# Start-up conditioning phase: layout of the modulation products in PSUM, their copies to SBUF, and the order of the two first norms on VectorE

A Trainium2 kernel in raw Bass, reviewed for correctness before it was run.

## The reference

~~~python
import jax, jax.numpy as jnp
from jax import lax
import numpy as np
D_MODEL = 1024
BATCH = 1
SEQ = 512
DEPTH = 2
GRID_W = 64
CTX_LEN = 256
EXPAND = 2
D_INNER = EXPAND * D_MODEL
HG_HEAD_DIM = 128
HG_HEADS = D_INNER // HG_HEAD_DIM
HG_STREAMS = 5
FT_GROUPS = 8
FT_GROUP_DIM = D_INNER // FT_GROUPS
CHUNK = 64
N_MIXERS = 2
N_HGRN = (DEPTH + 1) // 2
N_FOURIER = DEPTH // 2
EPS = 1e-6
def rms_norm(x, g):
    xf = x.astype(jnp.float32)
    var = jnp.mean(xf * xf, axis=-1, keepdims=True)
    return (xf * lax.rsqrt(var + EPS)).astype(x.dtype) * g
def adaln(cvec, w, b):
    m = jax.nn.silu(cvec) @ w + b
    return jnp.split(m, 3, axis=-1)
def chunk_scan(q, k, v, g, s0):
    B, H, N, Dk = q.shape
    Dv = v.shape[-1]
    nc = N // CHUNK
    def to_chunks(a):
        a = a.astype(jnp.float32).reshape(B, H, nc, CHUNK, a.shape[-1])
        return jnp.moveaxis(a, 2, 0)
    causal = jnp.tril(jnp.ones((CHUNK, CHUNK), dtype=bool))[:, :, None]
    def step(S, inp):
        qc, kc, vc, gc = inp
        b = jnp.cumsum(gc, axis=-2)
        diff = b[..., :, None, :] - b[..., None, :, :]
        decay = jnp.exp(jnp.where(causal, diff, -jnp.inf))
        scores = jnp.einsum('bhtc,bhtsc,bhsc->bhts', qc, decay, kc)
        o = (jnp.einsum('bhts,bhsv->bhtv', scores, vc)
             + jnp.einsum('bhtc,bhcv->bhtv', qc * jnp.exp(b), S))
        b_last = b[..., -1:, :]
        S_new = (jnp.exp(b_last)[..., 0, :, None] * S
                 + jnp.einsum('bhsc,bhsv->bhcv', kc * jnp.exp(b_last - b), vc))
        return S_new, o
    S_fin, o = lax.scan(step, s0, (to_chunks(q), to_chunks(k), to_chunks(v), to_chunks(g)))
    o = jnp.moveaxis(o, 0, 2).reshape(B, H, N, Dv)
    return o, S_fin
def hgrn_lower_bound(logits, j):
    p = jax.nn.softmax(logits.astype(jnp.float32), axis=0)
    return jnp.cumsum(p, axis=0)[j]
def hgrn_project(h, w_in, lb):
    B, N, _ = h.shape
    p = (h @ w_in).reshape(B, N, HG_STREAMS, HG_HEADS, HG_HEAD_DIM)
    p = jnp.transpose(p, (2, 0, 3, 1, 4))
    q = jax.nn.silu(p[0])
    lbh = lb.reshape(2, 1, HG_HEADS, 1, HG_HEAD_DIM)
    f = lbh + (1.0 - lbh) * jax.nn.sigmoid(p[1:3].astype(jnp.float32))
    return q, 1.0 - f, jnp.log(f), p[3], p[4]
def hgrn_readout(o, z, norm_g, w_out):
    y = rms_norm(o, norm_g).astype(z.dtype) * jax.nn.silu(z)
    B, H, N, d = y.shape
    return jnp.transpose(y, (0, 2, 1, 3)).reshape(B, N, H * d) @ w_out
def hgrn_mixer(h_ctx, h_lat, w_in, lb, norm_g, w_out, ctx_out):
    qc, kc, gc, vc, zc = hgrn_project(h_ctx, w_in, lb)
    ql, kl, gl, vl, zl = hgrn_project(h_lat, w_in, lb)
    B = h_lat.shape[0]
    s0 = jnp.zeros((B, HG_HEADS, HG_HEAD_DIM, HG_HEAD_DIM), jnp.float32)
    flip = lambda a: jnp.flip(a, axis=2)
    o_cf, s_cf = chunk_scan(qc, kc[0], vc, gc[0], s0)
    o_cb, s_cb = chunk_scan(flip(qc), flip(kc[1]), flip(vc), flip(gc[1]), s0)
    o_lf, _ = chunk_scan(ql, kl[0], vl, gl[0], s_cf)
    o_lb, _ = chunk_scan(flip(ql), flip(kl[1]), flip(vl), flip(gl[1]), s_cb)
    y_lat = hgrn_readout(o_lf + flip(o_lb), zl, norm_g, w_out)
    y_ctx = hgrn_readout(o_cf + flip(o_cb), zc, norm_g, w_out) if ctx_out else None
    return y_lat, y_ctx
def fourier_mixer(h, w_in, w_out):
    B, N, _ = h.shape
    u, z = jnp.split(h @ w_in, 2, axis=-1)
    ug = u.astype(jnp.float32).reshape(B, N, FT_GROUPS, FT_GROUP_DIM)
    y = jnp.fft.fft2(ug, axes=(1, 3), norm='ortho').real.reshape(B, N, D_INNER)
    return (y.astype(h.dtype) * jax.nn.silu(z)) @ w_out
def first_inputs(seed: int = 0) -> dict:
    key = jax.random.key(seed)
    ks = jax.random.split(key, 14)
    D, E = D_MODEL, D_INNER
    nrm = jax.random.normal
    return {
        'x': nrm(ks[0], (BATCH, SEQ, D), jnp.float32),
        'c': nrm(ks[1], (BATCH, D), jnp.float32),
        'ctx': nrm(ks[2], (BATCH, CTX_LEN, D), jnp.float32),
        'c_ctx': nrm(ks[3], (D,), jnp.float32),
        'ada_w': nrm(ks[4], (DEPTH, D, 3 * D), jnp.float32) * (0.5 * D ** -0.5),
        'ada_b': nrm(ks[5], (DEPTH, 3 * D), jnp.float32) * 0.01,
        'norm_g': 1.0 + 0.05 * nrm(ks[6], (DEPTH, D), jnp.float32),
        'hg_w_in': nrm(ks[7], (N_HGRN, D, HG_STREAMS * E), jnp.float32) * D ** -0.5,
        'hg_lb_logits': 0.5 * nrm(ks[8], (N_HGRN + 1, 2, E), jnp.float32),
        'hg_norm_g': 1.0 + 0.05 * nrm(ks[9], (N_HGRN, HG_HEAD_DIM), jnp.float32),
        'hg_w_out': nrm(ks[10], (N_HGRN, E, D), jnp.float32) * E ** -0.5,
        'ft_w_in': nrm(ks[11], (N_FOURIER, D, 2 * E), jnp.float32) * D ** -0.5,
        'ft_w_out': nrm(ks[12], (N_FOURIER, E, D), jnp.float32) * E ** -0.5,
        'final_g': 1.0 + 0.05 * nrm(ks[13], (D,), jnp.float32),
    }
def first_block(x, c, ctx, c_ctx, ada_w, ada_b, norm_g, hg_w_in, hg_lb_logits, hg_norm_g,
              hg_w_out, ft_w_in, ft_w_out, final_g):
    x_lat, x_ctx = x, ctx
    for i in range(DEPTH):
        ctx_out = i < DEPTH - 1
        j = i // N_MIXERS
        sh_l, sc_l, gt_l = adaln(c, ada_w[i], ada_b[i])
        h_lat = rms_norm(x_lat, norm_g[i]) * (1.0 + sc_l[:, None]) + sh_l[:, None]
        if i % N_MIXERS == 0:
            sh_c, sc_c, gt_c = adaln(c_ctx, ada_w[i], ada_b[i])
            h_ctx = rms_norm(x_ctx, norm_g[i]) * (1.0 + sc_c) + sh_c
            lb = hgrn_lower_bound(hg_lb_logits, j)
            y_lat, y_ctx = hgrn_mixer(h_ctx, h_lat, hg_w_in[j], lb, hg_norm_g[j], hg_w_out[j], ctx_out)
        else:
            y_lat = fourier_mixer(h_lat, ft_w_in[j], ft_w_out[j])
            if ctx_out:
                sh_c, sc_c, gt_c = adaln(c_ctx, ada_w[i], ada_b[i])
                h_ctx = rms_norm(x_ctx, norm_g[i]) * (1.0 + sc_c) + sh_c
                y_ctx = fourier_mixer(h_ctx, ft_w_in[j], ft_w_out[j])
        x_lat = x_lat + gt_l[:, None] * y_lat
        if ctx_out:
            x_ctx = x_ctx + gt_c * y_ctx
    return rms_norm(x_lat, final_g)
DEPTH_2 = 1
N_META = 16
D_RNN = 1024
N_RNN_HEADS = 4
RNN_HEAD_DIM = D_RNN // N_RNN_HEADS
RNN_CONV_WIDTH = 4
RG_LRU_C = 8.0
D_CONV = 1024
CONV_WIDTH = 31
D_FF = 2816
FFN_RESIDUAL_WEIGHT = 0.5
IN_SIZES = (D_RNN, D_RNN, D_CONV, D_CONV, D_MODEL, D_MODEL)
IN_TOTAL = sum(IN_SIZES)
IN_SPLITS = tuple(int(v) for v in np.cumsum(IN_SIZES)[:-1])
def rmsnorm(x, g):
    xf = x.astype(jnp.float32)
    y = xf * lax.rsqrt(jnp.mean(xf * xf, axis=-1, keepdims=True) + EPS)
    return (y * g.astype(jnp.float32)).astype(x.dtype)
def layernorm(x, g, b):
    xf = x.astype(jnp.float32)
    mu = jnp.mean(xf, axis=-1, keepdims=True)
    var = jnp.mean(jnp.square(xf - mu), axis=-1, keepdims=True)
    y = (xf - mu) * lax.rsqrt(var + EPS)
    return (y * g.astype(jnp.float32) + b.astype(jnp.float32)).astype(x.dtype)
def swiglu_ffn(h, w_gu, w_down):
    gate, up = jnp.split(h @ w_gu, 2, axis=-1)
    return (jax.nn.silu(gate) * up) @ w_down
def causal_depthwise_conv(x, w, b):
    k_width, channels = w.shape
    out = lax.conv_general_dilated(
        x, w[:, None, :].astype(x.dtype), window_strides=(1,), padding=((k_width - 1, 0),),
        dimension_numbers=("NWC", "WIO", "NWC"), feature_group_count=channels)
    return out + b
def rg_lru(x, w_a, b_a, w_x, b_x, lam):
    bsz, t_len, _ = x.shape
    xb = x.reshape(bsz, t_len, N_RNN_HEADS, RNN_HEAD_DIM)
    r = jax.nn.sigmoid((jnp.einsum("bthi,hij->bthj", xb, w_a).reshape(bsz, t_len, D_RNN) + b_a).astype(jnp.float32))
    i = jax.nn.sigmoid((jnp.einsum("bthi,hij->bthj", xb, w_x).reshape(bsz, t_len, D_RNN) + b_x).astype(jnp.float32))
    log_a = -RG_LRU_C * r * jax.nn.softplus(-lam.astype(jnp.float32))
    a = jnp.exp(log_a)
    u = jnp.sqrt(-jnp.expm1(2.0 * log_a)) * (i * x.astype(jnp.float32))
    def combine(left, right):
        a_l, h_l = left
        a_r, h_r = right
        return a_l * a_r, a_r * h_l + h_r
    _, h = lax.associative_scan(combine, (a, u), axis=1)
    return h.astype(x.dtype)
def token_mixer(h, w_in, b_in, rnn_conv_w, rnn_conv_b, rg_w_a, rg_b_a, rg_w_x, rg_b_x, rg_lambda,
                rnn_w_proj, conv_dw_w, conv_dw_b, conv_ln_g, conv_ln_b, conv_w_proj, conv_b_proj, w_out):
    proj = h @ w_in + b_in
    x_rnn, y_rnn, glu_v, glu_g, gate_a, gate_b = jnp.split(proj, IN_SPLITS, axis=-1)
    xr = causal_depthwise_conv(x_rnn, rnn_conv_w, rnn_conv_b)
    xr = rg_lru(xr, rg_w_a, rg_b_a, rg_w_x, rg_b_x, rg_lambda)
    y_a = (xr * jax.nn.gelu(y_rnn)) @ rnn_w_proj
    v = glu_v * jax.nn.sigmoid(glu_g)
    v = causal_depthwise_conv(v, conv_dw_w, conv_dw_b)
    v = jax.nn.silu(layernorm(v, conv_ln_g, conv_ln_b))
    y_b = v @ conv_w_proj + conv_b_proj
    merged = jax.nn.sigmoid(gate_a) * y_a + jax.nn.sigmoid(gate_b) * y_b
    return merged @ w_out
def second_inputs(seed: int = 0) -> dict:
    key = jax.random.key(seed)
    ks = iter(jax.random.split(key, 40))
    L = DEPTH_2
    f32 = jnp.float32
    def nrm(shape, fan_in):
        return jax.random.normal(next(ks), shape, f32) * (fan_in ** -0.5)
    def gain(shape):
        return 1.0 + 0.02 * jax.random.normal(next(ks), shape, f32)
    def bias(shape):
        return 0.01 * jax.random.normal(next(ks), shape, f32)
    x = jax.random.normal(next(ks), (BATCH, SEQ, D_MODEL), f32)
    meta_tokens = jax.random.normal(next(ks), (N_META, D_MODEL), f32)
    u = jax.random.uniform(next(ks), (L, D_RNN), f32, minval=0.9, maxval=0.999)
    s = u ** (1.0 / RG_LRU_C)
    rg_lambda = jnp.log(s) - jnp.log1p(-s)
    return {
        "x": x,
        "meta_tokens": meta_tokens,
        "ffn1_norm": gain((L, D_MODEL)),
        "ffn1_w_gu": nrm((L, D_MODEL, 2 * D_FF), D_MODEL),
        "ffn1_w_down": nrm((L, D_FF, D_MODEL), D_FF),
        "mix_norm": gain((L, D_MODEL)),
        "w_in": nrm((L, D_MODEL, IN_TOTAL), D_MODEL),
        "b_in": bias((L, IN_TOTAL)),
        "rnn_conv_w": nrm((L, RNN_CONV_WIDTH, D_RNN), RNN_CONV_WIDTH),
        "rnn_conv_b": bias((L, D_RNN)),
        "rg_w_a": nrm((L, N_RNN_HEADS, RNN_HEAD_DIM, RNN_HEAD_DIM), RNN_HEAD_DIM),
        "rg_b_a": bias((L, D_RNN)),
        "rg_w_x": nrm((L, N_RNN_HEADS, RNN_HEAD_DIM, RNN_HEAD_DIM), RNN_HEAD_DIM),
        "rg_b_x": bias((L, D_RNN)),
        "rg_lambda": rg_lambda,
        "rnn_w_proj": nrm((L, D_RNN, D_MODEL), D_RNN),
        "conv_dw_w": nrm((L, CONV_WIDTH, D_CONV), CONV_WIDTH),
        "conv_dw_b": bias((L, D_CONV)),
        "conv_ln_g": gain((L, D_CONV)),
        "conv_ln_b": bias((L, D_CONV)),
        "conv_w_proj": nrm((L, D_CONV, D_MODEL), D_CONV),
        "conv_b_proj": bias((L, D_MODEL)),
        "w_out": nrm((L, D_MODEL, D_MODEL), D_MODEL),
        "ffn2_norm": gain((L, D_MODEL)),
        "ffn2_w_gu": nrm((L, D_MODEL, 2 * D_FF), D_MODEL),
        "ffn2_w_down": nrm((L, D_FF, D_MODEL), D_FF),
        "final_norm": gain((D_MODEL,)),
    }
def second_block(x, meta_tokens, ffn1_norm, ffn1_w_gu, ffn1_w_down, mix_norm, w_in, b_in,
              rnn_conv_w, rnn_conv_b, rg_w_a, rg_b_a, rg_w_x, rg_b_x, rg_lambda, rnn_w_proj,
              conv_dw_w, conv_dw_b, conv_ln_g, conv_ln_b, conv_w_proj, conv_b_proj, w_out,
              ffn2_norm, ffn2_w_gu, ffn2_w_down, final_norm):
    bsz = x.shape[0]
    meta = jnp.broadcast_to(meta_tokens.astype(x.dtype)[None], (bsz, N_META, x.shape[-1]))
    h = jnp.concatenate([meta, x], axis=1)
    for l in range(DEPTH_2):
        h = h + FFN_RESIDUAL_WEIGHT * swiglu_ffn(rmsnorm(h, ffn1_norm[l]), ffn1_w_gu[l], ffn1_w_down[l])
        h = h + token_mixer(rmsnorm(h, mix_norm[l]), w_in[l], b_in[l], rnn_conv_w[l], rnn_conv_b[l],
                            rg_w_a[l], rg_b_a[l], rg_w_x[l], rg_b_x[l], rg_lambda[l], rnn_w_proj[l],
                            conv_dw_w[l], conv_dw_b[l], conv_ln_g[l], conv_ln_b[l], conv_w_proj[l],
                            conv_b_proj[l], w_out[l])
        h = h + FFN_RESIDUAL_WEIGHT * swiglu_ffn(rmsnorm(h, ffn2_norm[l]), ffn2_w_gu[l], ffn2_w_down[l])
    return rmsnorm(h, final_norm)[:, N_META:, :]
def setup_inputs(seed=0):
    out = dict(first_inputs(seed))
    for name, value in second_inputs(seed + 1).items():
        if name != "x":
            out[name + "_2"] = value
    return out
def reference(
    x, c, ctx, c_ctx, ada_w, ada_b, norm_g, hg_w_in, hg_lb_logits, hg_norm_g, hg_w_out, ft_w_in,
    ft_w_out, final_g, meta_tokens_2, ffn1_norm_2, ffn1_w_gu_2, ffn1_w_down_2, mix_norm_2,
    w_in_2, b_in_2, rnn_conv_w_2, rnn_conv_b_2, rg_w_a_2, rg_b_a_2, rg_w_x_2, rg_b_x_2,
    rg_lambda_2, rnn_w_proj_2, conv_dw_w_2, conv_dw_b_2, conv_ln_g_2, conv_ln_b_2,
    conv_w_proj_2, conv_b_proj_2, w_out_2, ffn2_norm_2, ffn2_w_gu_2, ffn2_w_down_2,
    final_norm_2,
):
    x = first_block(
        x, c, ctx, c_ctx, ada_w, ada_b, norm_g, hg_w_in, hg_lb_logits, hg_norm_g, hg_w_out,
        ft_w_in, ft_w_out, final_g,
    )
    return second_block(
        x, meta_tokens_2, ffn1_norm_2, ffn1_w_gu_2, ffn1_w_down_2, mix_norm_2, w_in_2, b_in_2,
        rnn_conv_w_2, rnn_conv_b_2, rg_w_a_2, rg_b_a_2, rg_w_x_2, rg_b_x_2, rg_lambda_2,
        rnn_w_proj_2, conv_dw_w_2, conv_dw_b_2, conv_ln_g_2, conv_ln_b_2, conv_w_proj_2,
        conv_b_proj_2, w_out_2, ffn2_norm_2, ffn2_w_gu_2, ffn2_w_down_2, final_norm_2,
    )
_drawn_inputs = setup_inputs
def setup_inputs(seed=0):
    import zlib
    import numpy as np
    out = dict(_drawn_inputs(seed))
    spreads = {}
    factors = {'ctx': 7.924,
     'c_ctx': 8.0,
     'ada_b': 4.779,
     'norm_g': 3.14,
     'hg_lb_logits': 6.511,
     'hg_norm_g': 4.358,
     'ffn1_norm_2': 6.461,
     'mix_norm_2': 6.388,
     'b_in_2': 9.824,
     'rnn_conv_b_2': 12.127,
     'rg_b_a_2': 61.123,
     'rg_b_x_2': 49.451,
     'conv_dw_b_2': 64.0,
     'conv_ln_g_2': 61.368,
     'conv_ln_b_2': 200.0,
     'conv_b_proj_2': 200.0,
     'ffn2_norm_2': 21.987,
     'final_norm_2': 21.067}
    for name, (base, spread) in spreads.items():
        noise = np.random.default_rng([zlib.crc32(name.encode()), seed]).standard_normal(out[name].shape)
        drawn = base * np.exp(spread * noise) if base else spread * noise
        out[name] = __import__('jax').numpy.asarray(drawn.astype(out[name].dtype))
    for name, factor in factors.items():
        out[name] = (out[name] * factor).astype(out[name].dtype)
    return out
~~~

## The kernel before

This version passed the check below.

Parts that the change does not touch are left out, as marked.

~~~python
from contextlib import ExitStack
import numpy as np
import concourse.bass as bass
from concourse import mybir
F32 = mybir.dt.float32
F32R = mybir.dt.float32r
I32 = mybir.dt.int32
ALU = mybir.AluOpType
ACT = mybir.ActivationFunctionType
ds = bass.ds
P = 128
D = 1024
KD = D // P
E = 2048
HEADS = E // P
T = 512
TT = T // P
TC = 256
CT = TC // P
TA = TC + T
AT = TA // P
GROUPS = 8
META = 16
TM = META + T
HALF = TM // 2
DFF = 2816
FT = DFF // P
FF_GROUPS = (8, 8, 6)
IN_HALVES = ("f2c",)
LAG = 4
DW = 31
RW = 4
EARLY = 4
Z_BANK = 2
BLOCKS_TO_FT = HEADS * 6 + 2 * KD
BLOCKS_TO_OUT = BLOCKS_TO_FT + 4 * GROUPS
OUT_ORDER = [BLOCKS_TO_OUT + 2 * m + n for n in range(2) for m in range(EARLY)]
LATE = 2
EPS = 1e-6
LEVELS = 7
BLK = KD * P
BF = 258
HALF_T = T // 2
FOLD = TT // 2
# ... lines 45 to 49 left out
VEC = {}
# ... lines 51 to 54 left out
NVEC = _at
PER = {"head": 18 + 2 * (KD - 1), "mix": 74}
WIDE = (0, 1, 2, 3, 4, 5, 7, 8, 10, 11, 12, 13)
RG_A, RG_X = 6, 9
YA_BANK = (0, 2, 4, 5)
ORDER = ((0, 1, 2, 3, 4), (1, 0, 5, 4, 3))
# ... lines 61 to 78 left out
class Region:
# ... lines 80 to 86 left out
    def over(self):
        return Region(self.nc, self.at)
def woven(t, at, size, n, first):
    wide = t.shape[2]
    step = n + (wide if first == 0 else -wide)
# ... lines 92 to 101 left out
def program(nc, wts, ada_in, gate_in, x_in, ctx_in, meta_in, vec_in, mask_in, ident_in, dft_in, chan_in, out):
    nblocks = wts.shape[0]
    with ExitStack() as top:
        def sem(name):
            return top.enter_context(nc.semaphore(name))
# ... lines 107 to 129 left out
        st_sum, st_sq = r.take("st_sum", [P, 2, T]), r.take("st_sq", [P, T])
        st_tmp, st_tmpc = r.take("st_tmp", [P, 2, T]), r.take("st_tmpc", [P, 3, TC])
        r_tail = r.over()
        z_rows = g.over().take("z_rows", [P, HEADS, T])
# ... lines 134 to 147 left out
        Q = h.take("Q", [P, 2, T])
        K = h.take("K", [P, 2, TA])
# ... lines 150 to 152 left out
        V = h.take("V", [P, AT, P])
        KT = h.take("KT", [P, 4, P])
        ST = h.take("ST", [P, TT, P])
# ... lines 156 to 160 left out
        ada_raw = (r_tail.take("ada_raw0", [P, 4, BLK]), h_tail.take("ada_raw1", [P, 12, BLK]))
        ada_row = r_tail.take("ada_row", [2, 4, T])
        f = r.over()
        x1 = f.take("x1", [P, KD, T])
# ... lines 165 to 191 left out
        hid_hi, hid_lo = m.take("hid_hi", [P, 8, TM], F32R), m.take("hid_lo", [P, 8, TM], F32R)
        sg, hid = m.take("sg", [P, TM]), m.take("hid", [P, TM])
        rate2 = m.take("rate2", [P, TM])
        m = b.over()
        a_hi, a_lo = m.take("a_hi", [P, KD, T], F32R), m.take("a_lo", [P, KD, T], F32R)
        gate = m.take("gate", [P, 2, KD, T])
        mk = m.over()
        cv = mk.take("cv", [P, KD, T])
        gvs, ggs = mk.take("gvs", [P, TM]), mk.take("ggs", [P, TM])
        vpad = mk.take("vpad", [P, DW - 1 + TM])
        xpad = mk.take("xpad", [P, 2, RW - 1 + TM + 1])
        xr = mk.take("xr", [P, 2, TM])
        xr_hi, xr_lo = mk.take("xr_hi", [P, 2, TM], F32R), mk.take("xr_lo", [P, 2, TM], F32R)
        yst = mk.take("yst", [P, 2, T])
        rr, ii = mk.take("rr", [P, 2, TM]), mk.take("ii", [P, 2, TM])
        pp, odd_taps = mk.take("pp", [P, 2, TM]), n2["tmp"][:, 1, 0:T]
        m = m.over()
        mg_hi, mg_lo = m.take("mg_hi", [P, KD, T], F32R), m.take("mg_lo", [P, KD, T], F32R)
        mt, centred_sq = m.take("mt", [P, 2, T]), m.take("centred_sq", [P, KD, T])
        m = b.over()
        fin = m.take("fin", [P, KD, T])
        ps = top.enter_context(nc.psum_tensor("ps", [P, 8, T], F32))
        w_loaded = [sem(f"w_loaded{s}") for s in range(2)]
        hi_ready = [sem(f"hi_ready{s}") for s in range(2)]
        lo_ready = [sem(f"lo_ready{s}") for s in range(2)]
        w_used = [sem(f"w_used{s}") for s in range(2)]
        vec_in_s, x_in_s, xc_in_s, const_in_s, dft_in_s, chan_in_s, x1_in_s, meta_in_s, out_s = [
            sem(n) for n in ("vec_loaded", "x_loaded", "ctx_loaded", "const_loaded", "dft_loaded",
                             "chan_loaded", "x1_loaded", "meta_loaded", "out_stored")]
        ident_in_s = sem("ident_loaded")
        ADA_LOADS = [(ada_raw[0][:], 0, 4), (ada_raw[1][:, 0:4], 4, 8), (ada_raw[1][:, 4:8], 8, 12),
                     (ada_raw[1][:, 8:12], 12, 16)]
        ada_part = sem("ada_part")
        ada_loaded = [sem(f"ada_loaded{n}") for n in range(len(ADA_LOADS))]
        gate_loaded, gate_used = sem("gate_loaded"), sem("gate_used")
        consts_set = sem("consts_set")
        small = {e: sem(f"small_{e}") for e in ("act", "dve")}
        own_s = {e: sem(f"own_{e}") for e in ("act", "dve")}
        ada_done, ada_copied, ada_scaled = sem("ada_done"), sem("ada_copied"), sem("ada_scaled")
        acc_free = sem("acc_free")
        pe_scan, act_scan, dve_scan = sem("pe_scan"), sem("act_scan"), sem("dve_scan")
        PE_SCAN, ACT_SCAN, DVE_SCAN = 17, 7, 11
        gates_ready = sem("gates_ready")
        k_grown, k_woven, tree_grown = sem("k_grown"), sem("k_woven"), sem("tree_grown")
        y_ready, y_hi_ready = sem("y_ready"), sem("y_hi_ready")
        y_cut = sem("y_cut")
        z_taken = sem("z_taken")
        kept_s, early_done = sem("kept_hi_done"), sem("early_done")
        def residual_sems(tag):
            return {k: sem(f"{tag}_{k}") for k in ("res", "sq", "add")}
        def norm_sems(tag, *steps):
            return {k: sem(f"{tag}_{k}") for k in steps}
        N0, N0C, N1, NMIX = [norm_sems(t, "sum", "mean", "root", "tmp", "hi", "lo") for t in ("n0", "n0c", "n1", "nmix")]
        NFIN, NOUT = norm_sems("nfin", "mean", "root", "hi", "lo"), norm_sems("nout", "sum", "mean", "root", "lo")
        NF1, NF2 = [norm_sems(t, "sum", "mean", "root", "hi", "lo") for t in ("nf1", "nf2")]
        R0, R0C, RC, RF, RD1, RM, RD2 = [
            residual_sems(t) for t in ("r0", "r0c", "rc", "rf", "rd1", "rm", "rd2")]
        meta_scaled, meta_hi = sem("meta_scaled"), sem("meta_hi")
        h_folded, z_out, cos_done = sem("h_folded"), sem("z_out"), sem("cos_done")
        p_hi_done, p_split = sem("p_hi_done"), sem("p_split")
        pe_ft, act_ft, dve_ft = sem("pe_ft"), sem("act_ft"), sem("dve_ft")
# ... lines 253 to 257 left out
        RP = {t: {"res": sem(f"{t}_res")} for t in ("f1a", "f1b", "f2a", "f2b")}
# ... lines 259 to 262 left out
        YA = {"res": sem("projection_read")}
        mg_sum, mg_hi_s, mg_lo_s = sem("mg_sum"), sem("mg_hi_done"), sem("mg_lo_done")
        PE_U, ACT_U, DVE_U = 2 * KD, 2 * KD, 2 * KD + 1
# ... lines 266 to 277 left out
        def rate(j):
            return rgc[:, 6:8].rearrange("p a k -> p (a k)")[:, ds(j, 1)]
        def hinted(eng, first, end):
            return nc.Fori(first, end, engines=[eng.engine], hint_back_edge=True)
        class Stream:
            def __init__(self):
# ... lines 284 to 296 left out
        def _(sp):
            sp.dma_start(vec[:], vec_in).then_inc(vec_in_s, 16)
            for n, (dst, a, b_) in enumerate(ADA_LOADS):
# ... lines 300 to 302 left out
                elif n == 1:
                    sp.dma_start(xc[:], ctx_in).then_inc(xc_in_s, 16)
            with sp.Fori(0, BLOCKS_TO_FT // 2) as i:
                for s in range(2):
# ... lines 307 to 325 left out
            for n in range(2 * KD):
                half, k = divmod(n, KD)
                c = slice(half * HALF_T, (half + 1) * HALF_T)
                sp.wait_ge(NOUT["lo"], n + 1)
                sp.dma_start(out[:, k, c], fin[:, k, c]).then_inc(out_s, 16)
            sp.wait_ge(out_s, 2 * KD * 16)
        @block.gpsimd
        def _(pool):
# ... lines 334 to 363 left out
            pool.dma_start(meta[:], meta_in).then_inc(meta_in_s, 16)
        @block.tensor
        def _(pe):
            st = Stream()
            def three(outs, whi, wlo, xhi, xlo, start, stop):
                for n, (w, x) in enumerate(((whi, xhi), (whi, xlo), (wlo, xhi))):
                    for o, xp in zip(outs, x):
                        last = nc.tensor.matmul(o, w, xp, start=start and n == 0,
                                                stop=stop and n == 2)
                return last
            def take(k):
                s, use = st.slot(k)
                pe.wait_ge(lo_ready[s], use + 2)
                return s
            def tiles(s, outs, xs, ks, start, stop, first=0):
                for n, k in enumerate(ks):
                    c = slice((first + n) * P, (first + n + 1) * P)
                    last = three(outs, w_hi[:, s, c], w_lo[:, s, c], *xs(k),
                                 start=start and n == 0, stop=stop and n == len(ks) - 1)
                return last
            def whole(hi, lo, a=0, b=T):
                return lambda k: ([hi[:, k, a:b]], [lo[:, k, a:b]])
            def halved(hi, lo):
                return lambda k: ([hi[:, k, 0:HALF], hi[:, k, HALF:TM]],
                                  [lo[:, k, 0:HALF], lo[:, k, HALF:TM]])
            def bank2(b):
                return [ps[:, b, 0:HALF], ps[:, b + 1, 0:HALF]]
            def mean(N, n, src, added=None, bank=6):
                if added:
                    pe.wait_ge(added["add"], KD + 1)
                else:
                    pe.wait_ge(N["sum"], 1)
                if n == TM:
                    for q in range(2):
                        last = nc.tensor.matmul(ps[:, 6 + q, 0:HALF], ones_d[:], src[:, q * HALF:(q + 1) * HALF],
                                                start=True, stop=True)
                else:
                    last = nc.tensor.matmul(ps[:, bank, 0:n], ones_d[:], src[:, 0:n], start=True, stop=True)
                last.then_inc(N["mean"], 1)
            def tile_cols(t):
                return slice(t * P, (t + 1) * P)
            pe.sem_inc(w_used[0], 1)
            pe.sem_inc(w_used[1], 1)
            pe.sem_inc(gate_used, 1)
            pe.wait_ge(consts_set, 1)
            pe.wait_ge(small["act"], 1)
            for n, (raw_, a, b_) in enumerate(ADA_LOADS):
                pe.wait_ge(ada_loaded[n], 16)
                for k in range(KD):
                    if n == 1 and k == KD - 2:
                        mean(N0, T, st_sum[:, 0])
                    last = nc.tensor.matmul(ps[0:2, n], csil[:, k], raw_[:, :, k * P:(k + 1) * P],
                                            start=k == 0, stop=k == KD - 1)
                last.then_inc(ada_part, 1)
                if n == 1:
                    mean(N0C, TC, st_sum[:, 1], bank=5)
            pe.wait_ge(ident_in_s, 16)
            pe.wait_ge(ada_copied, 4)
            for m_ in range(16):
                last = nc.tensor.transpose(ps[:, 7, 2 * m_:2 * m_ + 2], ada_row[:, m_ // 4, tile_cols(m_ % 4)],
                                           ident[0:2, 0:2])
            last.then_inc(ada_done, 1)
            pe.wait_ge(N0C["root"], 1)
            def tile(t):
                return slice(t * P, (t + 1) * P)
            def as_cut(N, xs, earlier=0):
                def of(k):
                    pe.wait_ge(N["lo"], k + 1 + earlier)
                    return xs(k)
                return of
            def pe_head(i, j):
                def free(k):
                    pe.wait_ge(acc_free, i * 6 + (k + (1 if k else 0)))
                parts = iter([(k, n) for k in range(2 * EARLY) for n in range(2)])
                def begin_output():
                    k, n = next(parts)
                    xs = as_cut({"lo": y_cut}, whole(y_hi, y_lo))
                    if n == 0:
                        s = take(k)
                        if k < EARLY:
                            pe.wait_ge(acc_free, HEADS * 6 - 1 + k)
                    at, half = k // EARLY * KD, (KD - (LATE if k >= EARLY else 0)) // 2
                    last = tiles(k % 2, [ps[:, k % EARLY]], xs, range(at + half * n, at + half * (n + 1)),
                                 k < EARLY and n == 0, False, half * n)
                    if n:
                        last.then_inc(w_used[k % 2], 1)
                def project(k, part):
                    if i is None:
                        begin_output()
                        return
                    a, c = Z_BANK if k == 4 else k % 2, 2 + k % 2
                    if part == "a":
                        s = take(k)
                        free(k)
                        xs = whole(h_hi, h_lo)
                        tiles(s, [ps[:, a]], as_cut(N0, xs) if j is None and k == 0 else xs, range(4), True, False)
                    elif part == "b":
                        xs = whole(h_hi, h_lo)
                        last = tiles(k % 2, [ps[:, a]], as_cut(N0, xs) if j is None and k == 0 else xs,
                                     range(4, 8), False, True, 4)
                        if k in (0, 4):
                            last.then_inc(w_used[k % 2], 1)
                    elif part == "c":
                        xs = whole(hc_hi, hc_lo, 0, TC)
                        tiles(k % 2, [ps[:, c, 0:TC]], as_cut(N0C, xs) if j is None and k == 1 else xs,
                              range(8), True, True
                              ).then_inc(w_used[k % 2], 1)
                    else:
                        free(k)
                        pe.wait_ge(gate_used, i + 2)
                        nc.tensor.matmul(ps[:, c, 2:4], modulated[:, 0], ones_h[:, 0:2], start=True, stop=True)
                        s = take(k)
                        nc.tensor.matmul(ps[:, c, 0:2], modulated[:, 1], ones_h[:, 0:2], start=True, stop=True
                                         ).then_inc(w_used[s], 1)
                def dve(n):
# ... lines 479 to 481 left out
                def turn_v_next():
# ... lines 483 to 485 left out
                    for n, t in enumerate(range(CT, AT)):
                        last = nc.tensor.transpose(ps[:, 6, tile(n)], v_st[:, tile(t)], ident[:])
                    if j is None:
                        last.then_inc(pe_scan, 1)
                def turn_v_context():
# ... lines 491 to 493 left out
                    for t in range(CT):
                        last = nc.tensor.transpose(ps[:, 6, tile(t)], v_st[:, tile(t)], ident[:])
                    last.then_inc(pe_scan, 1)
                def diagonal():
# ... lines 498 to 500 left out
                    for t in range(TT):
                        last = nc.tensor.matmul(ps[:, 4, tile(t)], ksum[:, tile(t)], q_st[:, tile(t)],
                                                start=True, stop=True)
                    last.then_inc(pe_scan, 1)
                def level(l):
# ... lines 506 to 512 left out
                    for t in range(TT):
                        last = nc.tensor.matmul(ps[:, 5 - l % 2, tile(t)], K_now[:, l % 2, tile(t)],
                                                woven(Q, t * P, P, 2 ** l, 1), start=True, stop=True)
                    last.then_inc(pe_scan, 1)
# ... lines 517 to 545 left out
                def norm():
                    if j is None:
                        return
                    act(6)
                    nc.tensor.matmul(ps[:, 5], ones_h[:], osq[:], start=True, stop=True).then_inc(pe_scan, 1)
                project(0, "a"); project(0, "b"); diagonal(); level(0)
                project(1, "a"); level(1); turn_v_context(); project(1, "b"); level(2)
# ... lines 553 to 704 left out
            def mean_of_half(N, n, half):
                c = n // 2
                pe.wait_ge(N["sum"], half + 1)
                nc.tensor.matmul(ps[:, 6 + half, 0:c], ones_d[:], n2["sum"][:, 0, half * c:(half + 1) * c],
                                 start=True, stop=True).then_inc(N["mean"], 1)
            def half_of(hi, lo, half, n):
                c = slice(TM - n + half * (n // 2), TM - n + (half + 1) * (n // 2))
# ... lines 712 to 726 left out
            def feed_forward(tags, before_, N, last_tag, n, x_, h_, late_mean, N_next):
# ... lines 728 to 730 left out
                arriving = as_cut(N, inner)
                def first(k):
                    if k == KD - 2:
                        late_mean()
# ... lines 735 to 744 left out
                for tag, count in zip(tags, FF_GROUPS):
                    S, before = ffn[tag]
                    early = 0 if before else 1
                    if early:
                        one(S, 0, 0, first)
                        if halves_:
                            pe.wait_ge(RF["add"], KD + 1)
                            nc.tensor.matmul(ps[:, 4], ones_d[:], n1["sum"][:, 0], start=True, stop=True
                                             ).then_inc(NFIN["mean"], 1)
                        st.leave(1)
                    with hinted(pe, 0, count - early) as i:
                        one(S, i, before + early, inner)
                    st.leave(count - early)
                    R = RP.get(tag, last_tag)
# ... lines 759 to 792 left out
            def rnn_out(ks, aside=None):
                st.enter(0, len(ks))
                for n, k in enumerate(ks):
# ... lines 796 to 800 left out
                    o, xs = [ps[:, YA_BANK[k % 4]]], from_scan if k == 0 else whole(a_hi, a_lo)
                    first = 0
                    if aside and n == 0:
                        first = 2
                        tiles(s, o, xs, range(first), True, False)
                        aside()
                    tiles(s, o, xs, range(first, KD), not first, True, first).then_inc(w_used[s], 1)
                st.leave(1)
            def ln_mean(bank, n, src):
                pe.wait_ge(ln_sum, n)
                nc.tensor.matmul(ps[:, bank], ones_d[:], src, start=True, stop=True).then_inc(ln_pe, 1)
            pe.wait_ge(mx_dve, (KD // 2 - 1) * 12)
            rnn_out((0, 1, 2, 3))
# ... lines 814 to 842 left out
            feed_forward(("f2a", "f2b", "f2c"), RM, NF2, RD2, T, (n_hi, n_lo), (hid_hi, hid_lo),
                         lambda: mean(NF2, T, n2["sum"][:, 0], RM), NOUT)
            mean_of_half(NOUT, T, 1)
        @block.scalar
        def _(act):
# ... lines 848 to 850 left out
            def cut(k, n=BLK):
                s, use = st.slot(k)
                act.wait_ge(w_loaded[s], use * 16 + 16)
                act.wait_ge(w_used[s], use + 1)
                run(w_hi[:, s, 0:n], w_raw[:, s, 0:n], ACT.Copy).then_inc(hi_ready[s], 1)
            def after(k, n=BLK):
                st.wait_done(act, k)
                cut(k + 2, n)
            def fetch_root():
                run(unused[:], eps[:], ACT.Sqrt)
            def root(N, acc, rt_, floor=eps[:]):
                act.wait_ge(N["mean"], 1)
                run(rt_, acc, ACT.Sqrt, bias=floor).then_inc(N["root"], 1)
            def norm_hi(N, hi, tmp, shift):
                for k in range(KD):
                    act.wait_ge(N["tmp"], k + 1)
                    run(hi(k), tmp(k), ACT.Identity, bias=shift(k)).then_inc(N["hi"], 1)
            def squares(R, src, sq):
                for k in range(KD):
                    if k > 1:
                        act.wait_ge(R["add"], k - 1)
                    run(sq(k), src(k), ACT.Square).then_inc(R["sq"], 1)
            def square_one(R, m_, src, sq, credit):
                act.wait_ge(R["res"], m_ + (1 + credit))
                act.wait_ge(R["add"], m_ + 2)
                run(sq, src, ACT.Square).then_inc(R["sq"], 1)
            for sem_ in (acc_free, z_out, mx_acc):
                act.sem_inc(sem_, 2)
            act.sem_inc(act_scan, ACT_SCAN)
            act.wait_ge(vec_in_s, 16)
            run(csil[:], vec[:, VEC["c"]:VEC["c"] + 2 * KD].rearrange("p (k n) -> p k n", n=2), ACT.Silu
                ).then_inc(small["act"], 1)
            act.wait_ge(consts_set, 2)
            run(lbt[:, 1:3], lbt[:, 1:3], ACT.Exp).then_inc(small["act"], 1)
            act.wait_ge(consts_set, 3)
            run(rgc[:, 1], rgc[:, 0], ACT.Exp, scale=-1.0).then_inc(small["act"], 1)
            act.wait_ge(x_in_s, 16)
            squares(R0, lambda k: x0[:, k], lambda k: st_tmp[:, k % 2])
            def copy_ada(n):
                act.wait_ge(ada_part, n + 1)
                run(ada_row[:, n], ps[0:2, n], ACT.Copy).then_inc(ada_copied, 1)
            copy_ada(0)
            act.wait_ge(xc_in_s, 16)
            squares(R0C, lambda k: xc[:, k], lambda k: st_tmpc[:, k % 2])
            root(N0, ps[:, 6], st_sq[:])
            root(N0C, ps[:, 5, 0:TC], st_tmpc[:, 2])
            copy_ada(1)
            cut(0)
            cut(1)
            copy_ada(2)
            copy_ada(3)
            def first_hi(N, hi, src, n):
                for k in range(KD):
                    act.wait_ge(N["tmp"], k + 1)
                    run(hi(k), src(k), ACT.Identity, bias=ada0[:, k, n:n + 1], scale=scale[:, n, k:k + 1]
                        ).then_inc(N["hi"], 1)
            act.wait_ge(ada_scaled, 1)
            first_hi(N0, lambda k: h_hi[:, k], lambda k: x0[:, k], 0)
            first_hi(N0C, lambda k: hc_hi[:, k], lambda k: xc[:, k], 1)
            def act_head(i, j, f):
                def pe(n):
                    act.wait_ge(pe_scan, j * PE_SCAN + n)
                def dve(n):
                    act.wait_ge(dve_scan, j * DVE_SCAN + n)
                def early_after(k):
                    if i is not None or j is None:
                        return
                    st.wait_done(act, k)
                    if EARLY <= k + 2 < 2 * EARLY:
                        s, use = st.slot(k + 2)
                        act.wait_ge(w_loaded[s], use * 16 + 16)
                        run(kept_hi[:, k + 2 - EARLY], w_raw[:, s, BLK - LATE * P:BLK], ACT.Copy).then_inc(kept_s, 1)
                    cut(k + 2)
                def refill(k):
                    if i is None:
                        return
                    if k == 3:
                        s, _ = st.slot(5)
                        st.wait_done(act, k)
                        act.sem_inc(hi_ready[s], 1)
                    else:
                        after(k)
                def stage(k):
# ... lines 934 to 948 left out
                    elif k == 3:
                        if j is not None:
                            pe(5)
                        run(v_st[:, TC:TA], a, ACT.Copy)
                        run(v_st[:, 0:TC], c[:, 0:TC], ACT.Copy).then_inc(acc_free, 1)
                    elif k == 4:
                        if j is not None:
# ... lines 956 to 961 left out
                def copy(n, dst, src):
                    if j is not None:
                        pe(n)
                        run(dst, src, ACT.Copy).then_inc(act_scan, 1)
                def weave(l):
                    if j is None:
# ... lines 968 to 972 left out
                    if l > 1:
                        pe((3, 4, 6, 7, 8)[l - 2])
                    run(K_now[:, l % 2], woven(K, TC, T, 2 ** l, 0), ACT.Copy).then_inc(k_woven, 1)
                def squares_of_output():
                    if j is not None:
# ... lines 978 to 983 left out
                def cut_output():
                    if f is not None:
                        act.wait_ge(y_ready, f + 1)
                        run(row(y_hi, f), ytmp[:], ACT.Copy).then_inc(y_hi_ready, 1)
                weave(0)
                copy(1, V[:, CT:AT].rearrange("p t v -> p (t v)"), ps[:, 6])
# ... lines 990 to 1066 left out
            def turned_hi(c):
                act.wait_ge(pe_ft, c * 2 + 1)
                run(t_hi[:], ps[:, 4], ACT.Copy).then_inc(act_ft, 1)
            def frequencies_hi(c):
                act.wait_ge(pe_ft, c * 2 + 2)
                run(row(g_hi, c)[:, HALF_T + 1:T], ps[:, 7, 1:HALF_T], ACT.Copy)
                act.wait_ge(cos_done, c + 1)
                run(row(g_hi, c)[:, 0:HALF_T + 1], p_cos[:], ACT.Copy).then_inc(act_ft, 1)
            st.enter(0, 2)
            gate_row(0, 0)
            act.wait_ge(dft_in_s, 16)
            run(F_hi[:], F_raw[:], ACT.Copy).then_inc(dft_split["act"], 1)
            gate_row(0, 1)
            act.wait_ge(chan_in_s, 16)
            run(C_hi[:], C_raw[:], ACT.Copy).then_inc(dft_split["act"], 1)
            st.leave(1)
            with hinted(act, 0, KD - 2) as c:
# ... lines 1084 to 1097 left out
            def act_group(i, j):
                def spectrum_hi(a):
# ... lines 1100 to 1102 left out
                    if j is not None:
                        act.wait_ge(pe_ft, j * 2 + (PE_U + 2))
                    run(p_hi[:, a], ps[:, a], ACT.Copy).then_inc(p_hi_done, 1)
                def odd_part(m_):
                    if j is not None:
                        act.wait_ge(pe_ft, j * 2 + (PE_U + 1 + m_))
                        run(o_sb[:, m_], ps[:, 5 + 2 * m_, 0:256], ACT.Copy).then_inc(act_ft, 1)
                def output_hi(m_):
                    if j is not None:
                        act.wait_ge(dve_ft, j * 4 + (DVE_U + 1 + 2 * m_))
                        run(row(y_hi, j * 2 + m_), yg[:], ACT.Copy).then_inc(act_ft, 1)
                after(0)
                odd_part(0)
# ... lines 1116 to 1146 left out
            act.wait_ge(meta_scaled, 1)
            run(xg_hi[:, :, 0:META], meta_g[:], ACT.Copy).then_inc(meta_hi, 1)
            raw_residual(RF, NF1, (1,) * EARLY + (2,) * (KD - EARLY), lambda m_: row(x1, m_),
                         lambda m_: row(xg_hi, m_)[:, META:TM],
# ... lines 1151 to 1158 left out
            def feed_forward(tags, last_R, n, last, gated, product, hi, aside):
                c0 = TM - n
                def one(S, j, before, passed):
# ... lines 1162 to 1167 left out
                    act.wait_ge(S["product"], i + (before + 1))
                    run(row(hi, i)[:, c0:TM], product[:, 0:n], ACT.Copy).then_inc(S["hi"], 1)
                for tag, count in zip(tags, FF_GROUPS):
                    S, before = ffn[tag]
# ... lines 1172 to 1189 left out
            def half_root(N, n, half):
                c = n // 2
                act.wait_ge(N["mean"], half + 1)
                run(n2["sq"][:, 0, half * c:(half + 1) * c], ps[:, 6 + half, 0:c], ACT.Sqrt, bias=eps[:]
                    ).then_inc(N["root"], 1)
# ... lines 1195 to 1197 left out
            with hinted(act, 0, KD // 2) as i:
# ... lines 1199 to 1224 left out
                for a in range(2):
                    dve(2 + a)
                    run(xr_hi[:, a], xr[:, a], ACT.Copy).then_inc(mx_act, 1)
                after(5)
                out_of(5, ggs[:], ACT.Sigmoid, b_in(3, 1))
# ... lines 1230 to 1253 left out
                for a in range(2):
                    dve(9 + a)
                    run(row(a_hi, i * 2 + a), yst[:, a], ACT.Copy).then_inc(mx_act, 1)
            st.leave(KD // 2)
            own.leave(KD // 2)
# ... lines 1259 to 1276 left out
            for k in range(KD):
# ... lines 1278 to 1281 left out
                act.wait_ge(ln_silu, k + 1)
                run(n_hi[:, k, 0:T], cv[:, k], ACT.Copy).then_inc(ln_hi, 1)
            st.leave(1)
            with hinted(act, 0, KD // 2) as i:
                st.enter(i, 2)
                for a in range(2):
                    after(a)
                    act.wait_ge(mg_sum, i * 2 + (a + 1))
                    run(row(mg_hi, i * 2 + a), mt[:, a], ACT.Copy).then_inc(mg_hi_s, 1)
            st.leave(KD // 2)
            raw_residual(RM, NF2, (1,) * KD, lambda m_: row(hb, m_)[:, META:TM], lambda m_: row(n_hi, m_)[:, META:TM],
# ... lines 1293 to 1304 left out
        def _(dve):
# ... lines 1306 to 1373 left out
            own.link(tt(lbt[:, 4], lbt[:, 1], lbt[:, 3], ALU.mult))
            own.mark(ts(lbt[:, 5], lbt[:, 4], -1.0, 1.0, ALU.mult, ALU.add))
            dve.wait_ge(small["act"], 3)
            z, w, w2, p_ = rgc[:, 1], rgc[:, 2], rgc[:, 3], rgc[:, 4]
            own.link(ts(w, z, 2.0, None, ALU.add))
            own.link(v.reciprocal(w, w))
            own.link(tt(w, w, z, ALU.mult))
            own.link(tt(w2, w, w, ALU.mult))
            own.link(ts(p_, w2, 1.0 / 19, None, ALU.mult))
            for n in range(17, 1, -2):
                own.link(stt(p_, p_, 1.0 / n, w2, ALU.add, ALU.mult))
            own.link(stt(p_, p_, 1.0, w, ALU.add, ALU.mult))
            own.link(ts(rgc[:, 5], lam, -1.0, 0.0, ALU.mult, ALU.max))
            own.link(stt(p_, p_, 2.0, rgc[:, 5], ALU.mult, ALU.add))
            ts(rgc[:, 6], p_, -8.0, None, ALU.mult)
            own.mark(ts(rgc[:, 7], p_, 8.0, None, ALU.mult))
            sum_squares(R0, KD, st_sum[:, 0], lambda k: st_tmp[:, k % 2])
            dve.wait_ge(R0["add"], KD)
            dve.sem_inc(N0["sum"], 1)
            sum_squares(R0C, KD, st_sum[:, 1, 0:TC], lambda k: st_tmpc[:, k % 2])
            dve.wait_ge(R0C["add"], KD)
            dve.sem_inc(N0C["sum"], 1)
            def over_root(N, x, rt_):
                dve.wait_ge(N["root"], 1)
                own.link(v.reciprocal(rt_, rt_))
                for k in range(KD):
                    tt(x[:, k], x[:, k], rt_, ALU.mult).then_inc(N["tmp"], 1)
            over_root(N0, x0, st_sq[:])
            cut(0)
            cut(1)
            over_root(N0C, xc, st_tmpc[:, 2])
            dve.wait_ge(ada_done, 1)
            own.link(tt(ada0[:, 0:16], ps[:, 7, 0:32].rearrange("p (m n) -> p m n", n=2),
                        vec[:, VEC["ada_b0"]:VEC["ada_b0"] + 16].unsqueeze(2).broadcast_to([P, 16, 2]), ALU.add))
            g0 = vec[:, VEC["norm_g0"]:VEC["norm_g0"] + KD]
            for n in range(2):
                own.mark(stt(scale[:, n], ada0[:, 8:16, n:n + 1].rearrange("p k n -> p (k n)"), 1.0, g0,
                             ALU.add, ALU.mult))
            own.wait()
            dve.sem_inc(ada_scaled, 1)
            def first_lo(N, x, n, tmp, hi, lo):
                for k in range(KD + 1):
                    if k < KD:
                        if k > 1:
                            dve.wait_ge(N["lo"], k - 1)
                        own.mark(ts(tmp(k), x[:, k], scale[:, n, k:k + 1], ada0[:, k, n:n + 1], ALU.mult, ALU.add))
                    if k:
                        own.wait(1 if k < KD else 0)
                        dve.wait_ge(N["hi"], k)
                        tt(lo(k - 1), tmp(k - 1), hi(k - 1).bitcast(F32), ALU.subtract).then_inc(N["lo"], 1)
            first_lo(N0, x0, 0, lambda k: st_tmp[:, k % 2], lambda k: h_hi[:, k], lambda k: h_lo[:, k])
            first_lo(N0C, xc, 1, lambda k: st_tmpc[:, k % 2], lambda k: hc_hi[:, k], lambda k: hc_lo[:, k])
            dve.wait_ge(const_in_s, 16)
            def dve_head(i, j, f):
                def pe(n):
                    dve.wait_ge(pe_scan, j * PE_SCAN + n)
                def mine(n):
                    dve.wait_ge(dve_scan, j * DVE_SCAN + n)
                def next_block(k):
                    if i is not None:
                        after(k)
                def early_after(k):
                    if i is not None:
                        return
                    if EARLY <= k + 2 < 2 * EARLY:
                        s, use = st.slot(k + 2)
                        dve.wait_ge(kept_s, k + 3 - EARLY)
                        tt(kept_lo[:, k + 2 - EARLY], w_raw[:, s, BLK - LATE * P:BLK],
                           kept_hi[:, k + 2 - EARLY].bitcast(F32), ALU.subtract)
                    cut(k + 2)
                def modulation():
                    if i is None:
                        return
                    s, use = st.slot(5)
                    dve.wait_ge(gate_loaded, i * 16 + 16)
                    dve.wait_ge(w_loaded[s], use * 16 + 16)
                    dve.wait_ge(w_used[s], use - 1)
                    for n in range(KD):
                        for a, raw in enumerate((gate_raw[:], w_raw[:, s])):
                            src = raw[:, n * P:(n + 1) * P]
                            if n == 0:
                                own.mark(ts(modulated[:, a], src, csil[:, n, 0:1], None, ALU.mult))
                                continue
                            own.wait(0 if n == KD - 1 and a else 1)
                            last = stt(modulated[:, a], src, csil[:, n, 0:1], modulated[:, a], ALU.mult, ALU.add)
                            if n < KD - 1:
                                own.mark(last)
# ... lines 1461 to 2165 left out
def kernel(**inputs):
# ... lines 2167 to 2175 left out
    for name, a in given.items():
        arrays[f"in_{name}_dram"] = a
        args.append(nc.dram_tensor(f"in_{name}_dram", a.shape, mybir.dt.from_np(a.dtype), kind="ExternalInput").ap())
    args.append(nc.dram_tensor("out_0_dram", (P, KD, T), F32, kind="ExternalOutput").ap())
# ... lines 2180 to 2183 left out
~~~

## The change

The first modulation product has only two output rows, so each 512-column matmul leaves most of the PE array idle. The change splits it into four 128-column matmuls, one per 32-column strip of the array and each in its own bank, so that the four can run together. ScalarE then evacuates three loads' worth of rows in one batch and the last load in a second batch. The context norm's scaling on VectorE moves behind the latent norm's split, so that the first projection can start sooner.

~~~diff
--- before.py
+++ after.py
@@ -218,8 +218,9 @@
         vec_in_s, x_in_s, xc_in_s, const_in_s, dft_in_s, chan_in_s, x1_in_s, meta_in_s, out_s = [
             sem(n) for n in ("vec_loaded", "x_loaded", "ctx_loaded", "const_loaded", "dft_loaded",
                              "chan_loaded", "x1_loaded", "meta_loaded", "out_stored")]
         ident_in_s = sem("ident_loaded")
+        QUAD = P // 4
         ADA_LOADS = [(ada_raw[0][:], 0, 4), (ada_raw[1][:, 0:4], 4, 8), (ada_raw[1][:, 4:8], 8, 12),
                      (ada_raw[1][:, 8:12], 12, 16)]
         ada_part = sem("ada_part")
         ada_loaded = [sem(f"ada_loaded{n}") for n in range(len(ADA_LOADS))]
@@ -409,19 +410,20 @@
             pe.wait_ge(small["act"], 1)
             for n, (raw_, a, b_) in enumerate(ADA_LOADS):
                 pe.wait_ge(ada_loaded[n], 16)
                 for k in range(KD):
-                    if n == 1 and k == KD - 2:
-                        mean(N0, T, st_sum[:, 0])
-                    last = nc.tensor.matmul(ps[0:2, n], csil[:, k], raw_[:, :, k * P:(k + 1) * P],
-                                            start=k == 0, stop=k == KD - 1)
+                    for q_ in range(4):
+                        last = nc.tensor.matmul(ps[q_ * QUAD:q_ * QUAD + 2, q_, n * P:(n + 1) * P], csil[:, k],
+                                                raw_[:, q_, k * P:(k + 1) * P], start=k == 0, stop=k == KD - 1)
                 last.then_inc(ada_part, 1)
+                if n == 0:
+                    mean(N0, T, st_sum[:, 0])
                 if n == 1:
                     mean(N0C, TC, st_sum[:, 1], bank=5)
             pe.wait_ge(ident_in_s, 16)
-            pe.wait_ge(ada_copied, 4)
+            pe.wait_ge(ada_copied, 2)
             for m_ in range(16):
-                last = nc.tensor.transpose(ps[:, 7, 2 * m_:2 * m_ + 2], ada_row[:, m_ // 4, tile_cols(m_ % 4)],
+                last = nc.tensor.transpose(ps[:, 7, 2 * m_:2 * m_ + 2], ada_row[:, m_ % 4, tile_cols(m_ // 4)],
                                            ident[0:2, 0:2])
             last.then_inc(ada_done, 1)
             pe.wait_ge(N0C["root"], 1)
             def tile(t):
@@ -885,21 +887,22 @@
             act.wait_ge(consts_set, 3)
             run(rgc[:, 1], rgc[:, 0], ACT.Exp, scale=-1.0).then_inc(small["act"], 1)
             act.wait_ge(x_in_s, 16)
             squares(R0, lambda k: x0[:, k], lambda k: st_tmp[:, k % 2])
-            def copy_ada(n):
-                act.wait_ge(ada_part, n + 1)
-                run(ada_row[:, n], ps[0:2, n], ACT.Copy).then_inc(ada_copied, 1)
-            copy_ada(0)
+            def copy_ada(first, end):
+                act.wait_ge(ada_part, end)
+                c = slice(first * P, end * P)
+                for q_ in range(4):
+                    last = run(ada_row[:, q_, c], ps[q_ * QUAD:q_ * QUAD + 2, q_, c], ACT.Copy)
+                last.then_inc(ada_copied, 1)
             act.wait_ge(xc_in_s, 16)
             squares(R0C, lambda k: xc[:, k], lambda k: st_tmpc[:, k % 2])
             root(N0, ps[:, 6], st_sq[:])
             root(N0C, ps[:, 5, 0:TC], st_tmpc[:, 2])
-            copy_ada(1)
+            copy_ada(0, 3)
             cut(0)
             cut(1)
-            copy_ada(2)
-            copy_ada(3)
+            copy_ada(3, 4)
             def first_hi(N, hi, src, n):
                 for k in range(KD):
                     act.wait_ge(N["tmp"], k + 1)
                     run(hi(k), src(k), ACT.Identity, bias=ada0[:, k, n:n + 1], scale=scale[:, n, k:k + 1]
@@ -1400,9 +1403,8 @@
                     tt(x[:, k], x[:, k], rt_, ALU.mult).then_inc(N["tmp"], 1)
             over_root(N0, x0, st_sq[:])
             cut(0)
             cut(1)
-            over_root(N0C, xc, st_tmpc[:, 2])
             dve.wait_ge(ada_done, 1)
             own.link(tt(ada0[:, 0:16], ps[:, 7, 0:32].rearrange("p (m n) -> p m n", n=2),
                         vec[:, VEC["ada_b0"]:VEC["ada_b0"] + 16].unsqueeze(2).broadcast_to([P, 16, 2]), ALU.add))
             g0 = vec[:, VEC["norm_g0"]:VEC["norm_g0"] + KD]
@@ -1421,8 +1423,9 @@
                         own.wait(1 if k < KD else 0)
                         dve.wait_ge(N["hi"], k)
                         tt(lo(k - 1), tmp(k - 1), hi(k - 1).bitcast(F32), ALU.subtract).then_inc(N["lo"], 1)
             first_lo(N0, x0, 0, lambda k: st_tmp[:, k % 2], lambda k: h_hi[:, k], lambda k: h_lo[:, k])
+            over_root(N0C, xc, st_tmpc[:, 2])
             first_lo(N0C, xc, 1, lambda k: st_tmpc[:, k % 2], lambda k: hc_hi[:, k], lambda k: hc_lo[:, k])
             dve.wait_ge(const_in_s, 16)
             def dve_head(i, j, f):
                 def pe(n):
~~~

## The check

The check is the build for the chip, then a run in the instruction-level simulator with its race detector on. The run must end, and the outputs must be finite and agree with the reference within bounds. The ways it can end:

A. it passes
B. a data race: two accesses to the same memory (SBUF, PSUM or DRAM) that nothing orders, a PSUM bank conflict among them
C. a semaphore race: a wait that different increments can meet, or an increment or clear that is not ordered with a wait and can change what the wait sees
D. deadlock or hang: instructions wait on each other for ever, whether the build finds the cycle, the simulator stops, or the run times out
E. NaN or inf turns up in an output or on the way
F. wrong values: finite, but they differ from the reference by more than the check allows
G. a read of memory that was never written or still holds another tile's data, or an access out of bounds
H. the build refuses the kernel: no space, an operand or instruction that the hardware rules do not allow, or a check of the builder such as low-precision accumulation
I. the chip stops the program with an error

## The review, before the run

**Layout.** Load `n`, strip `q_` writes `ps[q_*32 : q_*32+2, q_, n*P:(n+1)*P]`, which is block 4n+q. `copy_ada` keeps `q_` and the column range in `ada_row[:, q_, c]`. The transpose reads `ada_row[:, m_ % 4, tile_cols(m_ // 4)]`, which is block m_. This is consistent.

**Accumulation flags.** Each `q_` has its own bank and quadrant, so the four interleaved groups do not clear one another's bits. A later load's `start` clears bits only, and earlier columns keep their data. `diagonal()` already puts four `start=True` groups in one bank.

**Operands.** Output starts 0, 32, 64 and 96 are legal column tiles. ScalarE reads two rows from a quadrant start and writes rows 0:2. A small risk remains that the builder dislikes fp32 at strip 96.

**Counts.** `ada_part` reaches 4, and ScalarE waits for 3 and then 4. `ada_copied` gets 2, and PE waits for 2. In each batch only the last of the four copies increments, but ScalarE is in order, and `stage(3)` relies on the same thing.

**Deadlock.**
- `mean(N0, …)` after load 0 needs the DVE sum, which needs only `squares(R0)`. That does not sit behind a copy.
- `mean(N0C, …)` needs the context load and its squares, both ahead of any wait on PE's later work.
- ScalarE's `first_hi(N0C)` waits for `N0C["tmp"]`, now produced after `first_lo(N0)`. That in turn needs only `first_hi(N0)`, which is earlier on ScalarE. No cycle.

**PSUM banks 0–3.** Before, `copy_ada(n)` read bank n while PE filled bank n+1. Now every load writes all four banks. `copy_ada(0, 3)` waits for `ada_part` ≥ 3 and reads columns 0:384 of bank `q_`, quadrant `q_`. PE's next step waits only for `ada_loaded[3]` and then writes columns 384:512 of the same bank and quadrant.

No semaphore from ScalarE holds PE back until `ada_copied` ≥ 2, which comes after all four loads. The bytes are disjoint, but the Trainium skill's PSUM page says that a TensorE write and a ScalarE read in one bank and quadrant collide even at disjoint columns. Only the arrival time of load 3 separates them.

**xc on VectorE.** `over_root(N0C, xc, …)` now stands directly before `first_lo(N0C, xc, …)`. Its eight `tt(x[:, k], x[:, k], rt_, ALU.mult).then_inc(N["tmp"], 1)` are not marked in `own`, and VectorE never waits for `N0C["tmp"]`.

- `first_lo` at k = 0 issues `ts(tmp(0), x[:, 0], …)` with no wait. At k = 1 it issues the next `ts` on `x[:, 1]`, and `own.wait(1)` comes only afterwards. The last wait before these two reads is the link on the reciprocal, which precedes all eight writes.
- So the reads of `xc[:, 0]` and `xc[:, 1]` are unordered against their writes. From k = 2 on, the wait for the first `ts` covers the earlier writes.
- In the old order, `own.link(tt(ada0…))`, the `scale` marks and `own.wait()` stood between, and their completion covered the writes. `x0` still has that cover.

In-order issue does not save this under the kernel's own discipline. `modulated` is guarded with `own.wait(1)` at distance two, and `first_lo` waits for `N["lo"]` purely for a same-engine write-after-read on `tmp`. The Trainium skill's VectorE page likewise says that the automatic DRAIN after every VectorE op does not make a same-engine read-after-write safe. On the chip the six or seven intervening instructions probably hide it, but a detector that goes by semaphores would not accept it.

**Numerics.** The products and their accumulation order over k are unchanged. No read is uninitialised: `copy_ada` reads only columns already accumulated.

The place that deserves the least trust is the moved `over_root(N0C, xc, st_tmpc[:, 2])` directly ahead of its reader. Next is `copy_ada(0, 3)` beside load 3's matmuls. Both are ordering faults of the same class.

A 0.18, B 0.70, C 0.01, D 0.02, E 0.01, F 0.02, G 0.01, H 0.04, I 0.01

Forecast: B

## The result

The version failed with a data race.

~~~text
PsumBankConflict: PSUM bank conflict (core 0): PE WRITE(ps) and the earlier Activation READ(ps) both use PSUM bank 0, partitions 0-31, and nothing orders them: the earlier instruction is Activation instruction #22 and engine PE is only synchronized with Activation instructions through #19. Two engines may not access one 2048-byte PSUM bank within the same 32-partition quadrant at the same time, reads included and whether or not their bytes overlap (here partitions 0-1 on Activation and 0-1 on PE): the bank is one single-ported RAM per partition and the hardware does not arbitrate. On trn2 the NEFF runs to completion and NRT reports TRAINIUM_NC_ERROR_TYPE_PSUM_COLLISION (NRT_EXEC_COMPLETED_WITH_ERR, code 1004), a colliding read can return corrupted data and a colliding Activation or DVE write is mostly dropped; measured for every pairing of a PE write, an Activation read or write and a DVE read or write in one block, clean across quadrants and across banks. Order the two with a semaphore wait, or put them on different banks. (neuron-cc's scheduler fences such pairs, in a pass concourse does not run; Tile serializes the accesses to each PSUM bank.)
Prior Instruction I-5081 : ACT Activation wait:S[ada_part]>=3 out=[dt.float32@ada_row_106_set:[[2048, 2], [1, 384]]] in=[dt.float32@ps_set:[[4096, 2], [1, 384]], 0, 1, 0] func=ActivationFunctionType.Copy 
Current Instruction I-525 :  PE Matmult wait:S[ada_loaded3]>=16 out=[dt.float32@ps_set+384:[[4096, 2], [1, 128]]] in=[dt.float32@ada_raw1_105_set+8192:[[12288, 128], [1, 128]], dt.float32@csil_66_set:[[16, 128], [1, 2]]] start_tensor_calc=True stop_tensor_calc=False tile_size=(128, 32) tile_position=(0, 0) 
~~~

## The repair

A later version passed the same check. Against the failing version:

~~~diff
--- before.py
+++ after.py
@@ -404,18 +404,20 @@
             def tile_cols(t):
                 return slice(t * P, (t + 1) * P)
             pe.sem_inc(w_used[0], 1)
             pe.sem_inc(w_used[1], 1)
             pe.sem_inc(gate_used, 1)
             pe.wait_ge(consts_set, 1)
             pe.wait_ge(small["act"], 1)
             for n, (raw_, a, b_) in enumerate(ADA_LOADS):
                 pe.wait_ge(ada_loaded[n], 16)
+                if n == 3:
+                    pe.wait_ge(ada_copied, 1)
                 for k in range(KD):
                     for q_ in range(4):
                         last = nc.tensor.matmul(ps[q_ * QUAD:q_ * QUAD + 2, q_, n * P:(n + 1) * P], csil[:, k],
                                                 raw_[:, q_, k * P:(k + 1) * P], start=k == 0, stop=k == KD - 1)
                 last.then_inc(ada_part, 1)
                 if n == 0:
                     mean(N0, T, st_sum[:, 0])
                 if n == 1:
                     mean(N0C, TC, st_sum[:, 1], bank=5)
@@ -1412,18 +1414,19 @@
                 own.mark(stt(scale[:, n], ada0[:, 8:16, n:n + 1].rearrange("p k n -> p (k n)"), 1.0, g0,
                              ALU.add, ALU.mult))
             own.wait()
             dve.sem_inc(ada_scaled, 1)
             def first_lo(N, x, n, tmp, hi, lo):
                 for k in range(KD + 1):
                     if k < KD:
                         if k > 1:
                             dve.wait_ge(N["lo"], k - 1)
+                        dve.wait_ge(N["tmp"], k + 1)
                         own.mark(ts(tmp(k), x[:, k], scale[:, n, k:k + 1], ada0[:, k, n:n + 1], ALU.mult, ALU.add))
                     if k:
                         own.wait(1 if k < KD else 0)
                         dve.wait_ge(N["hi"], k)
                         tt(lo(k - 1), tmp(k - 1), hi(k - 1).bitcast(F32), ALU.subtract).then_inc(N["lo"], 1)
             first_lo(N0, x0, 0, lambda k: st_tmp[:, k % 2], lambda k: h_hi[:, k], lambda k: h_lo[:, k])
             over_root(N0C, xc, st_tmpc[:, 2])
             first_lo(N0C, xc, 1, lambda k: st_tmpc[:, k % 2], lambda k: hc_hi[:, k], lambda k: hc_lo[:, k])
             dve.wait_ge(const_in_s, 16)
~~~

## Which parts matter

Each of these was run through the same check:

- only the part of the repair at lines 413 to 413 (from `for k in range(KD):`) of the failing version: failed with a data race ("RaceCondition: Single-core race (core 0) / READ(xc_70) without proper synchronization with prior op WRITE(xc_70) which is DVE instruction #80, but this READ is only synchronized with DVE instructions through #79. / Prior Instruction I-7115 : DVE TensorTensor wait:S[own_dve]>=36 out=[dt.float32@xc_70_set:[[2048, 128], [1, 256]]] in=[dt.float32@xc_70_set:[[2048, 128], [1, 256]], dt.float32@st_tmpc_74_set+512:[[768, 128], [1, 256]]] op=AluOpType.mult  update:S[n0c_tmp]++1")
- only the part of the repair at lines 1421 to 1421 (from `own.mark(ts(tmp(k), x[:, k], scale[:, n, k:k + 1], ada0[:, k, n:n + 1]`) of the failing version: failed with a data race, as before

## Why

**The reported fault.** Before the change, load `n` of the modulation product went to bank `n`, and the copy of load `n` read only that bank. The new matmul writes `ps[q_ * QUAD:q_ * QUAD + 2, q_, n * P:(n + 1) * P]`, so every load writes banks 0 to 3, each in its own quadrant. The new `copy_ada(0, 3)` reads columns 0 to 383 of those banks and quadrants.

- ScalarE starts that copy at `act.wait_ge(ada_part, end)` with `end` 3, when load 2's matmuls are done.
- PE then waits only for `pe.wait_ge(ada_loaded[n], 16)` with `n` 3 before it writes columns 384 to 511 there.
- PE's first wait for a copy is `pe.wait_ge(ada_copied, 2)`, after all four loads.

The message names this pair. The reader waits for `S[ada_part]>=3` and reads `[[4096, 2], [1, 384]]` from offset 0, which is `q_` 0. The writer waits for `S[ada_loaded3]>=16` and writes `ps_set+384`. Its source offset 8192 is block 8 of `ada_raw[1]`, which gives `k` 0 and `q_` 0.

The instruction numbers fit a count of ScalarE's visible `run` calls. There are three small activations, eight squares of R0 (4–11), eight of R0C (12–19), two roots (20, 21) and the first copy (22). PE is ordered through #19 because `mean(N0C, …)` waits for a sum that needs the last R0C square. The count assumes that the hidden ScalarE lines add no instruction.

The bytes are disjoint. The rule is per bank and quadrant, so that does not help.

**The second fault, hidden behind the first.** `over_root(N0C, xc, st_tmpc[:, 2])` now stands directly before `first_lo(N0C, xc, …)`. Its eight multiplies increment only `N["tmp"]`, and VectorE never waited for that. The first `ts` of `first_lo` reads `xc[:, 0]` with no wait after the writes.

Previously the linked add into `ada0`, the marked `scale` operations and `own.wait()` stood between the writes and this read. With only the PSUM wait repaired, the check reports a read of `xc` against a write by a multiply that updates `n0c_tmp`. That write is DVE #80, while the read is ordered only through #79. The multiply reads `st_tmpc_74_set+512`, the third slot, and writes `xc` at offset 0, so it is trip `k` 0 of `over_root`.

**The repair.** Both parts are needed. The first alone ends in the `xc` race, and the second alone ends as before.

- `if n == 3: pe.wait_ge(ada_copied, 1)` makes load 3 wait for the first batch. Only the last of the four copies increments, but ScalarE is in order, so the other three are covered. It adds no cycle: that batch needs loads 0 to 2 and the two means, all earlier on PE.
- `dve.wait_ge(N["tmp"], k + 1)` waits for the multiply that wrote `x[:, k]`. `over_root` gives eight increments and the waits go up to 8.

Both are true orderings of the accesses, not a silenced report. The second wait also runs for N0. There it appears redundant, because `x0` still has the `ada0` link, the marks and `own.wait()` between write and read.

**What is not at fault.** The repair leaves alone the four strips, the row copies, the swapped `m_ % 4` and `m_ // 4`, the earlier `mean(N0, …)` and the two `ada_copied` counts. The version with them passes.

**Not settled.** No run shows whether `xc[:, 1]` would also be reported; by the code it has the same gap. The definition of `own` is left out, so its effect is read from its uses.

## On a chip

The PSUM fault can do harm on a chip: the Trainium skill's PSUM page measures a TensorE write against a ScalarE read in one bank and quadrant as error 1004, even at disjoint columns, with colliding readers mostly getting wrong data, provided the two overlap in time, which here depends on when load 3 arrives and when ScalarE reaches the copy (not run). The `xc` race is probably harmless in practice, because seven VectorE operations stand between write and read and the skill's VectorE page reports that a single intervening operation removed the stale read it measured; that is an observation and not a guarantee.

## The review in hindsight

The forecast was right, and both faults were found. The PSUM step that decided it was "`copy_ada(0, 3)` waits for `ada_part` ≥ 3 and reads columns 0:384 of bank `q_`, quadrant `q_`", set against PE's only next wait, `ada_loaded[3]`. The tool named exactly this pair. The `xc` step, "VectorE never waits for `N0C["tmp"]`", was confirmed by the run with only the PSUM wait added.

The ranking did not match the order in which the check met the two faults, though both were real. The review gave least trust to the moved `over_root` and put the PSUM pair second, while the check stopped at the PSUM pair first. The PSUM pair also has the stronger support for harm on a chip, and the review itself had already noted that the `xc` gap is probably hidden there. A smaller slip is "six or seven intervening instructions". For `xc[:, 0]` there are the seven later multiplies, and for `xc[:, 1]` six multiplies and the first `ts`, so it is seven in both cases.

## What to carry to other kernels

When a change spreads a producer's output over several PSUM banks, list for each bank and 32-partition quadrant every later write and every pending read, and find the semaphore between them; disjoint columns do not count. When a block of operations is moved on one engine, look for the waits that used to stand between its writes and their reader, because they may have ordered the pair only by position. After one race is repaired, run the check again: here the first report hid a second race.
